# A change to a kernel

A Trainium2 kernel in raw Bass. Each change is traced through the code before it is run; then its result is given, and at the end why.

## The inputs

From the reference program:

~~~python
D_MODEL = 1024
BATCH = 1
SEQ = 512
DEPTH = 2
EPS = 1e-6
RWKV_HEADS = 8
RWKV_HEAD_DIM = 64
RWKV_DIM = RWKV_HEADS * RWKV_HEAD_DIM
DECAY_LORA = 64
AAA_LORA = 64
GATE_LORA = 160
RWKV_IN = 3 * RWKV_DIM + DECAY_LORA + AAA_LORA + GATE_LORA
GN_EPS = 64e-5
MLA_HEADS = 4
MLA_NOPE = 64
MLA_ROPE = 32
MLA_QK = MLA_NOPE + MLA_ROPE
MLA_V = 64
MLA_DIM = MLA_HEADS * MLA_V
Q_LORA = 192
KV_LORA = 128
MLA_IN = Q_LORA + KV_LORA + MLA_ROPE
ROPE_THETA = 10000.0
Q_BLOCK = 128
GMLP_GROUPS = 4
GMLP_GROUP_DIM = 64
GMLP_DIM = GMLP_GROUPS * GMLP_GROUP_DIM
CHUNK = 128
GMLP_IN = 2 * GMLP_DIM
N_IN = RWKV_IN + MLA_IN + GMLP_IN
D_MIX = RWKV_DIM + MLA_DIM + GMLP_DIM
MEM_TOKENS = 256
MEM_HEADS = 4
MEM_HEAD_DIM = 64
MEM_DIM = MEM_HEADS * MEM_HEAD_DIM
N_GROUPS = 4
EXPERTS_PER_GROUP = 8
N_EXPERTS = N_GROUPS * EXPERTS_PER_GROUP
TOP_K = 2
D_EXPERT = 512
MOE_BLOCK = 128
kernel_name = 'hybrid_rwkv7_mla_gmlp_memxattn_hmoe'
~~~

The reference program's inputs, by name, type and shape:

~~~text
x: float32 [1, 512, 1024]
mem: float32 [1, 256, 1024]
positions: int32 [1, 512]
norm_mix_g: float32 [2, 1024]
w_in: float32 [2, 1024, 2688]
shift_mu: float32 [2, 1824]
rwkv_w0: float32 [2, 512]
rwkv_w_up: float32 [2, 64, 512]
rwkv_a0: float32 [2, 512]
rwkv_a_up: float32 [2, 64, 512]
rwkv_g_up: float32 [2, 160, 512]
rwkv_k_k: float32 [2, 512]
rwkv_k_a: float32 [2, 512]
rwkv_r_k: float32 [2, 8, 64]
rwkv_ln_g: float32 [2, 512]
rwkv_ln_b: float32 [2, 512]
mla_q_norm_g: float32 [2, 192]
mla_w_uq: float32 [2, 192, 384]
mla_kv_norm_g: float32 [2, 128]
mla_w_ukv: float32 [2, 128, 512]
mla_q_g: float32 [2, 96]
mla_k_g: float32 [2, 96]
gmlp_v_norm_g: float32 [2, 256]
gmlp_ws: float32 [2, 4, 128, 128]
gmlp_b: float32 [2, 4, 128]
w_out: float32 [2, 1024, 1024]
mem_norm_g: float32 [1024]
mem_w_kv: float32 [1024, 512]
mem_k_g: float32 [64]
norm_mem_g: float32 [2, 1024]
mem_w_q: float32 [2, 1024, 256]
mem_q_g: float32 [2, 64]
mem_w_o: float32 [2, 256, 1024]
norm_ffn_g: float32 [2, 1024]
moe_w_group: float32 [2, 1024, 4]
moe_b_group: float32 [2, 4]
moe_w_expert: float32 [2, 1024, 32]
moe_b_expert: float32 [2, 32]
moe_w1: float32 [2, 32, 1024, 512]
moe_w3: float32 [2, 32, 1024, 512]
moe_w2: float32 [2, 32, 512, 1024]
~~~

## The kernel

This version passes the check below. Parts that the changes do not touch are left out, as marked.

~~~python
import numpy as np
import concourse.bass as bass
from concourse import mybir
from contextlib import ExitStack
F32 = mybir.dt.float32
I32 = mybir.dt.int32
ALU = mybir.AluOpType
ACT = mybir.ActivationFunctionType
AX = mybir.AxisListType.X
P = 128
DEPTH, SEQ, D = 2, 512, 1024
NT = SEQ // P
KD = D // P
MEM = 256
RC = 4
RH, RN = 8, 64
HEADS = 4
QK, NOPE, HALF = 96, 64, 16
NG, NE, EPG = 4, 32, 8
DE = 512
HM = DE // P
CAP = 64
# ... lines 23 to 44 left out
        self.sem, self.n = sem, 0
    def on(self, eng):
        def step(ins):
            self.n += 1
            ins.then_inc(self.sem, 1)
            eng.wait_ge(self.sem, self.n)
        return step
def build(nc, xT_d, memT_d, pos_d, inv_d, colp_d, memcol_d, w_in_d, lora_d, gup_d, gup2_d, wuq_d, wukv_d, wsT_d,
          gb_d, w_out_d, wkv_d, wm_d, wr_d, br_d, we_d, out_d):
    ctx = ExitStack()
    with ctx:
        ys_d = nc.dram_tensor("expert_rows", (NE * CAP, D), F32, kind="Internal").ap()
        def sb(name, shape, dt=F32):
            return ctx.enter_context(nc.sbuf_tensor(name, shape, dt))
        stage = []
        held = [ExitStack()]
        def sem(name):
            stage.append(held[0].enter_context(nc.semaphore(name)))
            return stage[-1]
# ... lines 64 to 81 left out
        B = [ctx.enter_context(nc.psum_tensor(f"bank{i}", [P, 512], F32)) for i in range(8)]
        xT = sb("xT", [P, KD, SEQ])
        hT = sb("hT", [P, KD, SEQ])
        ring = sb("ring", [P, 6, 4096])
        arena = sb("arena", [P, 10880])
        ident = sb("ident", [P, P])
        ones_mean = sb("ones_mean", [P, P])
        ones = sb("ones", [P, P])
        head_sum = sb("head_sum", [P, P])
        head_mean = sb("head_mean", [P, P])
# ... lines 92 to 99 stand in the diff
        slot0 = sb("slot0", [P, NE])
        epsc = sb("epsc", [P, 3])
# ... lines 102 to 108 left out
        wr = sb("wr", [P, KD, NG + NE])
        brb = sb("brb", [P, NG + NE])
# ... lines 111 to 115 left out
        small = sb("small", [P, 640])
        smalli = sb("smalli", [P, 64], I32)
        rT = arena[:, 0:2048].rearrange("p (c t) -> p c t", c=RC)
        kT = arena[:, 2048:4096].rearrange("p (c t) -> p c t", c=RC)
# ... lines 120 to 128 left out
        def ring_view(unit, first, n):
            return ring[:, unit, first:first + n]
# ... lines 131 to 147 left out
        vch, ach, gch = Chain(s_vc), Chain(s_ac), Chain(s_gp)
# ... lines 149 to 152 left out
        with nc.Block() as block:
# ... lines 154 to 163 left out
            def _(eng):
                g = gch.on(eng)
                def fill(t, v):
                    g(eng.memset(t, v))
                def keep(t, pattern, base, cm, op, other):
                    g(eng.affine_select(out=t, in_=t, compare_op=op, fill=other, base=base, pattern=pattern,
                                        channel_multiplier=cm))
# ... lines 171 to 182 left out
                keep(mask4[:, 1, :], [[1, P]], 0, -1, ALU.is_gt, 0.0)
                keep(mask4[:, 2, :], [[1, P]], 0, -1, ALU.is_ge, 0.0)
# ... lines 185 to 199 stand in the diff
                        fill(head_pick[64 * e:64 * e + 64, c, 2 * c + e:2 * c + e + 1], 1.0)
                fill(scan_keep[:, :], 1.0)
# ... lines 202 to 299 left out
        vch, ach, gch = Chain(s_vc), Chain(s_ac), Chain(s_gp)
        s_par = layer_sem("params_loaded")
        s_sq, s_sqd = layer_sem("squares"), layer_sem("squares_summed")
        s_rt, s_h = layer_sem("norm_root"), layer_sem("h_ready")
# ... lines 304 to 307 left out
        s_e = [layer_sem(f"expert_weights{u}") for u in range(6)]
        with nc.Fori(0, DEPTH) as layer:
# ... lines 310 to 409 left out
            with nc.Block() as block:
# ... lines 411 to 580 left out
                def _(eng):
# ... lines 582 to 625 left out
                    for i in range(NT):
# ... lines 627 to 631 left out
                        last.then_inc(s_pj, 1)
# ... lines 633 to 643 stand in the diff
            Stmp = ring_view(4, 1024, 256).rearrange("p (c t) -> p c t", c=RC)
            STb = [ap.rearrange("p (c t) -> p c t", c=RC) for ap in (ring_view(4, 3328, 512), h_flat[:, 3072:3584])]
            s_bz, s_wb, s_kv = sem("state_blocks_zeroed"), sem("tril_ak_v"), sem("state_kv")
# ... lines 647 to 665 stand in the diff
                    def outputs(n):
                        s, tok = n % 2, slice(n * P, (n + 1) * P)
                        for c in range(RC):
# ... lines 669 to 672 left out
                            for m, Z in ((3, fours(Vt[s])), (2, fours(flat(Um)))):
                                for e in range(2):
                                    rows = slice(64 * e, 64 * e + 64)
                                    last = nc.tensor.matmul(B[6 + s][rows, o], Z[:, c, rows],
                                                            big[s][:, 2 * c + e, m, :], start=n == 0 and m == 3,
# ... lines 678 to 684 stand in the diff
                            for q, src in enumerate((vT, BT, kT)):
# ... lines 686 to 746 stand in the diff
                                                        Vt[s][:, h * 64:(h + 1) * 64], start=True, stop=True)
                            last.then_inc(s_wb, 1)
                        for s in range(2):
                            n = n0 + s
                            tok = slice(n * P, (n + 1) * P)
                            eng.wait_ge(s_xa, levels + 20 + 2 * (s + 1))
                            if n:
                                eng.wait_ge(s_stc, n)
# ... lines 755 to 776 left out
                            if n < NT - 1:
                                for h in range(RH):
                                    rows = slice(64 * (h % 2), 64 * (h % 2) + 64)
# ... lines 780 to 783 left out
                        outputs(n0 + 1)
                @block.gpsimd
# ... lines 786 to 807 stand in the diff
                        for s in range(2):
                            n = n0 + s
                            eng.wait_ge(s_u, n + 1)
                            eng.activation(flat(Um), B[2][:, :], ACT.Copy).then_inc(s_uc, 1)
                            if s:
                                eng.wait_ge(s_y, n)
                                eng.activation(rT[:, :, (n - 1) * P:n * P], fours(B[6][:, :]),
                                               ACT.Copy).then_inc(s_yc, 1)
                        eng.wait_ge(s_y, n0 + 2)
                        eng.activation(rT[:, :, (n0 + 1) * P:(n0 + 2) * P], fours(B[7][:, :]),
                                       ACT.Copy).then_inc(s_yc, 1)
                @block.vector
                def _(eng):
                    v = vch.on(eng)
                    k = 0
# ... lines 823 to 862 stand in the diff
                                eng.wait_ge(s_w, n)
                                eng.wait_ge(s_wbc, n + 1)
# ... lines 865 to 876 left out
                            for e in range(2):
                                rows = slice(64 * e, 64 * e + 64)
# ... lines 879 to 1400 left out
            GE = 4
            GS = GE * CAP
            selg = [arena[:, 4096 + 1024 * z:5120 + 1024 * z].rearrange("p (i s) -> p i s", i=NT) for z in range(2)]
            xgg = [hT[:, 4 * z:4 * z + 4, :].rearrange("p c t -> p (c t)").rearrange("p (k s) -> p k s", k=KD)
# ... lines 1405 to 1407 left out
            hid = [arena[:, 7680 + 256 * u:7936 + 256 * u].rearrange("p (m s) -> p m s", m=HM) for u in range(2)]
# ... lines 1409 to 1414 stand in the diff
                                    for z in range(5)]
            rankm = arena[:, 10512:10656].rearrange("p (e i) -> p e i", i=NT)
            rank = arena[:, 10656:10784].rearrange("p (i n) -> p i n", i=NT)
            gmax, gsum, m1, m2, ratio, gate1, gate2, idx, slot = [small[:, 4 * z:4 * z + 4] for z in range(9)]
            eg, goh, gt = [small[:, 64 + 16 * z:80 + 16 * z].rearrange("p (i n) -> p i n", i=NT) for z in range(3)]
            gates = em
            cntf = small[:, 128:160]
# ... lines 1422 to 1430 stand in the diff
            s_sel, s_g, s_ua = sem("selection"), sem("gathered"), sem("up_half_done")
            s_xg, s_mu, s_hr, s_th = sem("tokens_ready"), sem("up_done"), sem("up_copied"), sem("up_flipped")
# ... lines 1433 to 1435 left out
            def bc(ap, n):
                return ap.unsqueeze(2).to_broadcast([P, NT, n])
            def row(ap, n):
                return ap.unsqueeze(1).to_broadcast([P, NT, n])
            with nc.Block() as block:
                @block.sync
                def _(eng):
                    for j in range(3):
                        load_unit(eng, 1, j, 1, s_e[3 + j])
# ... lines 1445 to 1458 stand in the diff
                            kk = 4 * (z % 2) + k
# ... lines 1460 to 1472 left out
                    last.then_inc(s_rk, 1)
# ... lines 1474 to 1479 stand in the diff
                                       ACT.Copy).then_inc(s_htc, 1)
# ... lines 1481 to 1485 left out
                def _(eng):
# ... lines 1487 to 1493 stand in the diff
                        v(eng.tensor_tensor(out, src, bc(best, n), ALU.is_ge))
# ... lines 1495 to 1500 left out
                    eng.sem_inc(s_gd, 1)
# ... lines 1502 to 1509 left out
                    eng.sem_inc(s_rt2, 1)
                    v(eng.tensor_tensor(ratio, m2, m1, ALU.subtract))
                    eng.sem_inc(s_ed, 1)
# ... lines 1513 to 1519 left out
                    v(eng.tensor_scalar(tmp, M, 1e5, -1e5, ALU.mult, ALU.add))
# ... lines 1521 to 1556 stand in the diff
                        last = nc.tensor.matmul(B[0][CAP * half:CAP * half + CAP, :], sel0[:, i, :],
# ... lines 1558 to 1577 left out
            def pe_up_half(u, x, half, bank):
                for k in range(4 * half, 4 * half + 4):
                    for j in range(2):
                        last = nc.tensor.matmul(bank[CAP * j:CAP * j + CAP, :], x[:, k, :], up_w(u, j, k),
                                                start=k == 0, stop=k == KD - 1)
                return last
# ... lines 1584 to 1604 left out
            with nc.Block() as block:
                @block.sync
                def _(eng):
                    eng.sem_inc(s_yo[0], 32)
                    eng.sem_inc(s_yo[1], 32)
                    def turn(g, u, more):
                        z = u % 2
                        if more:
                            eng.wait_ge(s_ua, GE * g + (u + 1))
                            load_unit(eng, z, 0, GE * g + (u + 2), s_e[3 * z])
                            eng.wait_ge(s_mu, GE * g + (u + 1))
                            load_unit(eng, z, 1, GE * g + (u + 2), s_e[3 * z + 1])
                            eng.wait_ge(s_dn, GE * g + (u + 1))
                            load_unit(eng, z, 2, GE * g + (u + 2), s_e[3 * z + 2])
                        eng.wait_ge(s_ys, GE * g + (u + 3))
                        store_rows(eng, z, GE * g + u)
# ... lines 1621 to 1625 left out
                    for z in range(2):
# ... lines 1627 to 1648 stand in the diff
                            if u >= 2:
                                eng.wait_ge(s_xg, GE * g + (GE + u - 1))
                            pe_gather_k(1 - z, 2 * u, b_gather[u % 2])
                        eng.wait_ge(s_hr, GE * g + (u + 1))
                        pe_flip(b_flip[w], hr[w]).then_inc(s_th, 1)
                        if more:
                            pe_gather_k(1 - z, 2 * u + 1, b_gather[u % 2]).then_inc(s_g, 1)
                        eng.wait_ge(s_e[3 * w + 2], 32 * g + 16 * (u // 2 + 1))
# ... lines 1657 to 1669 stand in the diff
                        w = u % 2
                        eng.wait_ge(s_mu, GE * g + (u + 1))
                        eng.activation(hr[w], b_up[w][:, :], ACT.Copy).then_inc(s_hr, 1)
                        eng.wait_ge(s_th, GE * g + (u + 1))
                        eng.activation(sg[w], up_half(b_flip[w], 0), ACT.Silu).then_inc(s_sg, 1)
# ... lines 1675 to 1679 left out
                def _(eng):
                    eng.sem_inc(s_ys, 2)
                    select(eng, 0, rankm[:, 0:GE, :]).then_inc(s_sel, 1)
                    select(eng, 1, rankm[:, GE:2 * GE, :]).then_inc(s_sel, 1)
# ... lines 1684 to 1689 stand in the diff
                        eng.wait_ge(s_yo[w], 64 * g + 32 * (u // 2 + 1))
                        eng.tensor_copy(ysb[w], b_down[w][:, :]).then_inc(s_ys, 1)
                    def turn(g, z, u, more):
                        w = u % 2
                        eng.wait_ge(s_sg, GE * g + (u + 1))
                        eng.tensor_tensor(hid[w], sg[w], up_half(b_flip[w], 1), ALU.mult).then_inc(s_hd, 1)
                        if more:
                            eng.wait_ge(s_g, GE * g + (GE + u + 1))
                            eng.tensor_copy(xg_out(1 - z, u), b_gather[u % 2][:, :]).then_inc(s_xg, 1)
                            if u == 0:
                                select(eng, z, rankm[:, bass.ds(GE * (g + 2), GE), :]).then_inc(s_sel, 1)
                        rows_out(g, u)
# ... lines 1702 to 1742 left out
                                                 stop=True).then_inc(o_sem["add"], 1)
# ... lines 1744 to 1773 left out
                                eng.wait_ge(o_sem["add"], k + 1)
# ... lines 1775 to 1825 left out
    L = DEPTH
# ... lines 1827 to 1847 left out
    wr = np.concatenate([i["moe_w_group"], i["moe_w_expert"]], 2).reshape(L, 8, P, NG + NE).transpose(0, 2, 1, 3)
# ... lines 1849 to 1887 left out
~~~

## The check

Each version is built for the chip and then run in the instruction-level simulator with its race detector on. The run must end, and the outputs must be finite and agree with the reference within bounds. A version can fail by a data race, a semaphore race, a deadlock, NaN or inf, wrong values, a read of memory that it has not written, or a refusal by the build. The simulator fills memory that was never written with NaN and refuses most reads of bytes that still belong to an earlier tile.

## Change 1, to the kernel above

~~~diff
--- before.py
+++ after.py
@@ -92,8 +92,9 @@
         before = sb("before", [P, P])
         mask4 = sb("mask4", [P, 4, P])
         causal = sb("causal", [P, P])
-        pair1 = sb("pair1", [P, P])
-        lvl = sb("lvl", [P, 6, 64])
+        pair = sb("pair", [P, 32])
+        eye = sb("eye", [P, 64])
+        lvl = sb("lvl", [P, 5, 32])
         scan_keep = sb("scan_keep", [P, SEQ])
         head_pick = sb("head_pick", [P, RC, 32])
         slot_iota = sb("slot_iota", [P, SEQ])
@@ -185,15 +186,20 @@
                 keep(mask4[:, 3, :], [[1, P]], 0, -1, ALU.is_ge, 0.0)
                 fill(causal[:, :], 0.0)
                 keep(causal[:, :], [[-1, P]], 0, 1, ALU.is_ge, -BIG)
-                fill(pair1[:, :], 0.0)
-                v = pair1[:, :].rearrange("p (a b) -> p a b", b=2)[:, :, 0]
-                keep(v, [[-2, 64]], -1, 1, ALU.not_equal, 1.0)
-                fill(lvl[:, :, :], 1.0)
-                for L in range(6):
+                wide = arena[:, 0:384].rearrange("p (l t) -> p l t", l=6)
+                fill(wide[:, 5, :], 0.0)
+                keep(wide[:, 5, :], [[-2, 64]], -1, 1, ALU.not_equal, 1.0)
+                fill(wide[:, 0:5, :], 1.0)
+                for L in range(5):
                     b = 2 << L
-                    v = lvl[:, L, :].rearrange("p (a j) -> p a j", j=b)
+                    v = wide[:, L, :].rearrange("p (a j) -> p a j", j=b)
                     keep(v, [[-2 * b, 64 // b], [0, b]], 0, 1, ALU.is_ge, 0.0)
                     keep(v, [[2 * b, 64 // b], [0, b]], b, -1, ALU.is_gt, 0.0)
+                for R in (slice(0, 64), slice(64, P)):
+                    odd = slice(R.start // 2, R.stop // 2)
+                    g(eng.tensor_copy(lvl[R, :, :], wide[R, 0:5, odd]))
+                    g(eng.tensor_copy(pair[R, :], wide[R, 5, odd]))
+                    g(eng.tensor_copy(eye[R, :], ident[R, R]))
                 fill(head_pick[:, :, :], 0.0)
                 for c in range(RC):
                     for e in range(2):
@@ -633,11 +639,13 @@
                         if n in between:
                             between[n]()
             big = [ring[:, n, :].rearrange("p (h m t) -> p h m t", h=RH, m=4) for n in range(2)]
-            XL = [ring_view(2, 1024 * n, 1024).rearrange("p (h t) -> p h t", h=RH) for n in range(2)]
-            XU = [ring_view(2, 2048 + 1024 * n, 1024).rearrange("p (h t) -> p h t", h=RH) for n in range(2)]
+            XU = [ring_view(2, 1024 * n, 1024).rearrange("p (h t) -> p h t", h=RH) for n in range(2)]
+            XUc = ring_view(2, 2048, 1024).rearrange("p (h t) -> p h t", h=2 * RH)
+            XLc = ring_view(2, 3072, 1024).rearrange("p (h t) -> p h t", h=2 * RH)
             h_flat = hT[:, :, :].rearrange("p k t -> p (k t)")
             Vt, Bt, Kt = [[h_flat[:, 512 * (3 * n + q):512 * (3 * n + q) + 512] for n in range(2)] for q in range(3)]
-            T1 = [ring_view(4, 1280 + 1024 * n, 1024).rearrange("p (h t) -> p h t", h=RH) for n in range(2)]
+            T1c = ring_view(4, 1280, 512).rearrange("p (h t) -> p h t", h=2 * RH)
+            T1j = ring_view(4, 1792, 1024).rearrange("p (h t) -> p h t", h=2 * RH)
             Wm = [ap.rearrange("p (h t) -> p h t", h=RH) for ap in (ring_view(4, 0, 512), h_flat[:, 3584:4096])]
             Um = ring_view(4, 512, 512).rearrange("p (h t) -> p h t", h=RH)
             ST = ring_view(5, 0, 256).rearrange("p (c t) -> p c t", c=RC)
@@ -647,19 +655,35 @@
             s_wbc = sem("tril_ak_v_copied")
             s_tr, s_tc = sem("chunk_transposed"), sem("chunk_copied")
             s_g4, s_gm = sem("products_done"), sem("products_masked")
+            s_am, s_xi, s_xz = sem("products_kept"), sem("inverse_start_by_pool"), sem("inverse_zeroed")
             s_x0, s_xt, s_xc = sem("inverse_start"), sem("inverse_flipped"), sem("inverse_flip_copied")
-            s_xd = sem("inverse_flipped_by_dve")
+            s_xd, s_xe = sem("inverse_flipped_by_dve"), sem("inverse_diagonal_copied")
             s_t1, s_tm, s_u1, s_xa = sem("level_a"), sem("level_a_masked"), sem("level_b"), sem("level_added")
             s_w, s_wc, s_u, s_uc = sem("w_done"), sem("w_copied"), sem("u_done"), sem("u_copied")
             s_y, s_yc, s_st, s_stc = sem("y_done"), sem("y_copied"), sem("state_done"), sem("state_kept")
-            def odd4(ap, L):
+            HALVES = (slice(0, 64), slice(64, P))
+            def odd(ap, L):
                 return ap.rearrange("p h (a two j) -> p h a two j", two=2, j=2 << L)[:, :, :, 1, :]
+            def odd1(ap, L):
+                return ap.rearrange("p (a two j) -> p a two j", two=2, j=2 << L)[:, :, 1, :]
+            def packed(ap, L):
+                return ap.rearrange("p (h a j) -> p h a j", h=4, j=2 << L)
+            def packed1(ap, L):
+                return ap.rearrange("p (a j) -> p a j", j=2 << L)
             def four(ap):
                 return ap.rearrange("p (h t) -> p h t", h=4)
             def quarter(ap, q):
-                return ap[q // 2][:, 4 * (q % 2):4 * (q % 2) + 4, :]
-            def level_rows(L):
-                return slice(0, 64) if L == 5 else slice(0, P)
+                return ap[:, 4 * q:4 * q + 4, :]
+            def start_block(eng, step, s):
+                for R in HALVES:
+                    step(eng.tensor_tensor(even(XLc[R, RH * s:RH * s + RH, :]), even(big[s][R, :, 0, R]),
+                                           pair[R, :].unsqueeze(1).to_broadcast([64, RH, 32]), ALU.mult))
+                x = even(XLc[:, RH * s:RH * s + RH, :])
+                return eng.tensor_tensor(x, x, even1(eye[:, :]).unsqueeze(1).to_broadcast([P, RH, 32]), ALU.add)
+            def even(ap):
+                return ap.rearrange("p h (a two) -> p h a two", two=2)[:, :, :, 0]
+            def even1(ap):
+                return ap.rearrange("p (a two) -> p a two", two=2)[:, :, 0]
             with nc.Block() as block:
                 @block.tensor
                 def _(eng):
@@ -678,7 +702,25 @@
                                                             stop=m == 2)
                         last.then_inc(s_y, 1)
                     for n0 in (0, 2):
-                        flips, turned, levels = 8 * (n0 // 2), 16 * (n0 // 2), 24 * (n0 // 2)
+                        flips, turned, levels = 4 * (n0 // 2), 16 * (n0 // 2), 24 * (n0 // 2)
+                        if n0:
+                            eng.wait_ge(s_wbc, 2)
+                            eng.wait_ge(s_stc, 2)
+                        for s in range(2):
+                            n = n0 + s
+                            tok = slice(n * P, (n + 1) * P)
+                            for c in range(RC):
+                                g = RH * n + 2 * c
+                                if g >= 4:
+                                    eng.wait_ge(s_gm, g - 2)
+                                    eng.wait_ge(s_am, g - 2)
+                                for m, (lt, rt) in enumerate(((AT, BT), (kT, AT), (BT, rT), (kT, rT))):
+                                    for e in range(2):
+                                        rows = slice(64 * e, 64 * e + 64)
+                                        last = nc.tensor.matmul(B[2 + (g + e) % 4][:, m * P:(m + 1) * P],
+                                                                lt[rows, c, tok], rt[rows, c, tok], start=True,
+                                                                stop=True)
+                                last.then_inc(s_g4, 1)
                         for s in range(2):
                             n = n0 + s
                             tok = slice(n * P, (n + 1) * P)
@@ -686,61 +728,57 @@
                                 i = 3 * n + q
                                 if i >= 2:
                                     eng.wait_ge(s_tc, i - 1)
-                                if n0 and q == 0 and s == 0:
-                                    eng.wait_ge(s_wbc, 2)
-                                    eng.wait_ge(s_stc, 2)
                                 for c in range(RC):
                                     last = nc.tensor.transpose(B[i % 2][:, c * P:(c + 1) * P], src[:, c, tok],
                                                                ident[:, :])
                                 last.then_inc(s_tr, 1)
-                            for h in range(RH):
-                                g = RH * n + h
-                                rows = slice(64 * (h % 2), 64 * (h % 2) + 64)
-                                if g >= 4:
-                                    eng.wait_ge(s_gm, g - 3)
-                                bank = B[2 + g % 4]
-                                a_, b_ = AT[rows, h // 2, tok], BT[rows, h // 2, tok]
-                                k_, r_ = kT[rows, h // 2, tok], rT[rows, h // 2, tok]
-                                for m, (lt, rt) in enumerate(((a_, b_), (k_, a_), (b_, r_), (k_, r_))):
-                                    last = nc.tensor.matmul(bank[:, m * P:(m + 1) * P], lt, rt, start=True, stop=True)
-                                last.then_inc(s_g4, 1)
-                        eng.wait_ge(s_x0, n0 + 2)
+                        eng.wait_ge(s_tc, 3 * n0 + 6)
+                        eng.wait_ge(s_gm, RH * n0 + 2 * RH)
                         if n0:
                             eng.wait_ge(s_yc, 2)
-                        for q in range(4):
-                            for h in range(4):
-                                last = nc.tensor.transpose(B[4 + (q + 2) % 4][:, h * P:(h + 1) * P],
-                                                           quarter(XL, q)[:, h, :], ident[:, :])
-                            last.then_inc(s_xt, 1)
-                        eng.wait_ge(s_tc, 3 * n0 + 6)
-                        for L in range(6):
-                            m = level_rows(L)
+                        for L in range(5):
                             for q in range(4):
                                 if L:
                                     eng.wait_ge(s_xa, levels + 4 * (L - 1) + q + 1)
-                                if L == 5:
-                                    for h in range(4):
-                                        last = nc.tensor.transpose(B[4 + q][:, h * P:(h + 1) * P],
-                                                                   quarter(XU, q)[:, h, :], ident[:, :])
-                                    last.then_inc(s_xt, 1)
-                                if L == 0:
-                                    eng.wait_ge(s_xc, flips + q + 1)
-                                for h in range(4):
-                                    last = nc.tensor.matmul(B[q][m, h * P:(h + 1) * P],
-                                                            big[q // 2][:, 4 * (q % 2) + h, 0, m],
-                                                            quarter(XU, q)[:, h, :], start=True, stop=True)
+                                else:
+                                    eng.wait_ge(s_x0, n0 + q // 2 + 1)
+                                for i in range(4):
+                                    for R in HALVES:
+                                        last = nc.tensor.matmul(packed1(B[q][R, i * 32:(i + 1) * 32], L),
+                                                                big[q // 2][R, 4 * (q % 2) + i, 0, R],
+                                                                odd1(XUc[R, 4 * q + i, :], L), start=True, stop=True)
                                 last.then_inc(s_t1, 1)
                             for q in range(4):
                                 eng.wait_ge(s_tm, levels + 4 * L + q + 1)
-                                if 1 <= L <= 4:
+                                if L:
                                     eng.wait_ge(s_xd, turned + 4 * (L - 1) + q + 1)
-                                else:
-                                    eng.wait_ge(s_xc, flips + 4 + (q + 1 if L else 0))
-                                for h in range(4):
-                                    last = nc.tensor.matmul(B[4 + q][m, h * P:(h + 1) * P],
-                                                            quarter(XL, q)[m, h, m],
-                                                            quarter(T1, q)[m, h, :], start=True, stop=True)
+                                for i in range(4):
+                                    for R in HALVES:
+                                        last = nc.tensor.matmul(B[4 + q][R, i * 32:(i + 1) * 32], XLc[R, 4 * q + i, :],
+                                                                T1c[R, 4 * q + i, :], start=True, stop=True)
                                 last.then_inc(s_u1, 1)
+                        for q in range(4):
+                            s = q // 2
+                            eng.wait_ge(s_xa, levels + 16 + q + 1)
+                            eng.wait_ge(s_xe, n0 + s + 1)
+                            for i in range(4):
+                                last = nc.tensor.transpose(B[4 + q][0:64, i * 64:(i + 1) * 64],
+                                                           XU[s][0:64, 4 * (q % 2) + i, 0:64], ident[0:64, 0:64])
+                            last.then_inc(s_xt, 1)
+                            for i in range(4):
+                                last = nc.tensor.matmul(B[q][0:64, i * 64:(i + 1) * 64],
+                                                        big[s][64:128, 4 * (q % 2) + i, 0, 0:64],
+                                                        XU[s][64:128, 4 * (q % 2) + i, 64:128], start=True, stop=True)
+                            last.then_inc(s_t1, 1)
+                        for q in range(4):
+                            eng.wait_ge(s_tm, levels + 20 + q + 1)
+                            eng.wait_ge(s_xc, flips + q + 1)
+                            for i in range(4):
+                                last = nc.tensor.matmul(B[4 + q][0:64, i * 64:(i + 1) * 64], XLc[0:64, 4 * q + i, :],
+                                                        T1j[0:64, 4 * q + i, :], start=True, stop=True)
+                            last.then_inc(s_u1, 1)
+                        if n0 == 0:
+                            eng.wait_ge(s_xz, 1)
                         for s in range(2):
                             for h in range(RH):
                                 last = nc.tensor.matmul(B[s][:, h * 64:(h + 1) * 64], big[s][:, h, 1, :],
@@ -786,22 +824,43 @@
                 def _(eng):
                     eng.memset(STb[0], 0.0).then_inc(s_bz, 1)
                     eng.memset(STb[1], 0.0).then_inc(s_bz, 1)
+                    g = gch.on(eng)
+                    for n0 in (0, 2):
+                        if n0:
+                            eng.wait_ge(s_xa, 24)
+                        for R in HALVES:
+                            g(eng.tensor_copy(XLc[R, :, :].rearrange("p h (a two) -> p h a two", two=2)[:, :, :, 1],
+                                              eye[R, :].rearrange("p (a two) -> p a two", two=2)[:, :, 1]
+                                              .unsqueeze(1).to_broadcast([64, 2 * RH, 32])))
+                        eng.wait_ge(s_am, RH * n0 + RH)
+                        start_block(eng, g, 0).then_inc(s_xi, 1)
+                        if n0 == 0:
+                            eng.memset(XU[0][64:128, :, 0:64], 0.0)
+                            eng.memset(XU[1][64:128, :, 0:64], 0.0).then_inc(s_xz, 1)
                 @block.scalar
                 def _(eng):
                     for n0 in (0, 2):
                         if n0:
                             eng.wait_ge(s_y, n0)
+                        for n in (n0, n0 + 1):
+                            for h in range(RH):
+                                g = RH * n + h
+                                eng.wait_ge(s_g4, g // 2 + 1)
+                                eng.activation(big[n % 2][:, h, 0, :], B[2 + g % 4][:, 0:P], ACT.Copy).then_inc(s_am, 1)
                         for i in range(3 * n0, 3 * n0 + 6):
                             dst = (Vt, Bt, Kt)[i % 3][(i // 3) % 2]
                             eng.wait_ge(s_tr, i + 1)
                             eng.activation(dst, B[i % 2][:, :], ACT.Copy).then_inc(s_tc, 1)
+                        for s in range(2):
+                            eng.wait_ge(s_xa, 24 * (n0 // 2) + 12 + 2 * (s + 1))
+                            for R in HALVES:
+                                last = eng.activation(XU[s][R, :, R.start:R.start + 32],
+                                                      XUc[R, RH * s:RH * s + RH, 0:32], ACT.Copy)
+                            last.then_inc(s_xe, 1)
                         for q in range(4):
-                            eng.wait_ge(s_xt, 4 * n0 + q + 1)
-                            eng.activation(quarter(XU, q), four(B[4 + (q + 2) % 4][:, :]),
+                            eng.wait_ge(s_xt, 2 * n0 + q + 1)
+                            eng.activation(quarter(XLc, q)[0:64], four(B[4 + q][0:64, 0:256]),
                                            ACT.Copy).then_inc(s_xc, 1)
-                        for q in range(4):
-                            eng.wait_ge(s_xt, 4 * n0 + 4 + q + 1)
-                            eng.activation(quarter(XL, q), four(B[4 + q][:, :]), ACT.Copy).then_inc(s_xc, 1)
                         for s in range(2):
                             eng.wait_ge(s_wb, n0 + s + 1)
                             eng.activation(flat(Wm[s]), B[s][:, :], ACT.Copy).then_inc(s_wbc, 1)
@@ -823,40 +882,57 @@
                     for n0 in (0, 2):
                         if n0:
                             eng.wait_ge(s_y, n0)
+                        def start_flip(s):
+                            return eng.transpose(XUc[:, RH * s:RH * s + RH, :].rearrange("p h t -> p (h t)"),
+                                                 XLc[:, RH * s:RH * s + RH, :].rearrange("p h t -> p (h t)"))
                         for s in range(2):
                             n = n0 + s
                             for h in range(RH):
                                 g = RH * n + h
-                                eng.wait_ge(s_g4, g + 1)
-                                eng.tensor_tensor(big[s][:, h, :, :],
-                                                  B[2 + g % 4][:, :].rearrange("p (m t) -> p m t", m=4),
-                                                  mask4[:, :, :], ALU.mult).then_inc(s_gm, 1)
-                            eng.wait_ge(s_gm, RH * (n + 1))
-                            v(eng.tensor_tensor(XL[s], big[s][:, :, 0, :],
-                                                pair1[:, :].unsqueeze(1).to_broadcast([P, RH, P]), ALU.mult))
-                            eng.tensor_tensor(XL[s], XL[s], ident[:, :].unsqueeze(1).to_broadcast([P, RH, P]),
-                                              ALU.add).then_inc(s_x0, 1)
+                                eng.wait_ge(s_g4, g // 2 + 1)
+                                eng.tensor_tensor(big[s][:, h, 1:4, :],
+                                                  B[2 + g % 4][:, P:4 * P].rearrange("p (m t) -> p m t", m=3),
+                                                  mask4[:, 1:4, :], ALU.mult).then_inc(s_gm, 1)
+                                if s and h == 5:
+                                    eng.wait_ge(s_xi, n0 // 2 + 1)
+                                    start_flip(0).then_inc(s_x0, 1)
+                        eng.wait_ge(s_am, RH * n0 + 2 * RH)
+                        v(start_block(eng, v, 1))
+                        start_flip(1).then_inc(s_x0, 1)
                         def turn_blocks(q):
                             eng.wait_ge(s_xa, k - 3 + q)
-                            eng.transpose(quarter(XL, q).rearrange("p h t -> p (h t)"),
-                                          quarter(XU, q).rearrange("p h t -> p (h t)")).then_inc(s_xd, 1)
-                        for L in range(6):
-                            m = level_rows(L)
-                            shape = [m.stop, 4, 32 >> L, 2 << L]
+                            eng.transpose(quarter(XLc, q).rearrange("p h t -> p (h t)"),
+                                          quarter(XUc, q).rearrange("p h t -> p (h t)")).then_inc(s_xd, 1)
+                        for L in range(5):
                             for q in range(4):
                                 k += 1
                                 eng.wait_ge(s_t1, k)
-                                eng.tensor_tensor(odd4(quarter(T1, q)[m], L), odd4(four(B[q][m, :]), L),
-                                                  lvl[m, L, :].rearrange("p (a j) -> p a j", j=2 << L)
-                                                  .unsqueeze(1).to_broadcast(shape), ALU.mult).then_inc(s_tm, 1)
+                                eng.tensor_tensor(quarter(T1c, q), four(B[q][:, 0:P]),
+                                                  lvl[:, L, :].unsqueeze(1).to_broadcast([P, 4, 32]),
+                                                  ALU.mult).then_inc(s_tm, 1)
                             for q in range(4):
                                 eng.wait_ge(s_u1, k - 3 + q)
-                                x = odd4(quarter(XU, q)[m], L)
-                                eng.tensor_tensor(x, odd4(four(B[4 + q][m, :]), L), x, ALU.add).then_inc(s_xa, 1)
-                                if L < 4 and q:
-                                    turn_blocks(q - 1)
+                                if L < 4:
+                                    x = odd(quarter(XUc, q), L)
+                                    eng.tensor_tensor(x, packed(B[4 + q][:, 0:P], L), x, ALU.add).then_inc(s_xa, 1)
+                                    if q:
+                                        turn_blocks(q - 1)
+                                    continue
+                                for R in HALVES:
+                                    last = eng.tensor_tensor(
+                                        XU[q // 2][R, 4 * (q % 2):4 * (q % 2) + 4, R.start + 32:R.stop],
+                                        four(B[4 + q][R, 0:P]), quarter(XUc, q)[R, :, 32:64], ALU.add)
+                                last.then_inc(s_xa, 1)
                             if L < 4:
                                 turn_blocks(3)
+                        for q in range(4):
+                            k += 1
+                            eng.wait_ge(s_t1, k)
+                            eng.tensor_copy(quarter(T1j, q)[0:64], four(B[q][0:64, 0:256])).then_inc(s_tm, 1)
+                        for q in range(4):
+                            eng.wait_ge(s_u1, k - 3 + q)
+                            eng.tensor_copy(XU[q // 2][0:64, 4 * (q % 2):4 * (q % 2) + 4, 64:128],
+                                            four(B[4 + q][0:64, 0:256])).then_inc(s_xa, 1)
                         for s in range(2):
                             n = n0 + s
                             if n:
@@ -1409,6 +1485,7 @@
             ysb = [arena[:, 8192 + 512 * u:8704 + 512 * u] for u in range(2)]
             sel0 = arena[:, 4096:4352].rearrange("p (i s) -> p i s", i=NT)
             xr0 = arena[:, 9216:9728]
+            lgT = arena[0:36, 9216:9728]
             xg0, spread = hT[:, 0, :], hT[:, 1, :]
             lg = arena[:, 9728:9872].rearrange("p (i n) -> p i n", i=NT)
             em, oh1, oh2, M, tmp = [arena[:, 9872 + 128 * z:10000 + 128 * z].rearrange("p (i n) -> p i n", i=NT)
@@ -1422,9 +1499,10 @@
             slots_i = [smalli[:, 4 * k:4 * k + 4] for k in range(2)]
             MORE = 2 * SEQ // CAP
             more_e, more_b, more_n = smalli[0:1, 16:16 + MORE], smalli[0:1, 32:32 + MORE], smalli[0:1, 48:49]
-            more_x, more_cum = cntf[0:1, :], small[0:1, 160:192]
+            more_x, more_cum, more_c = cntf[0:1, :], small[0:1, 160:192], small[0:1, 224:256]
             more_f, more_s = small[0:1, 192:192 + MORE], small[0:1, 208:208 + MORE]
-            more_t = arena[0:1, 4096:4096 + MORE * NE].rearrange("p (j e) -> p j e", e=NE)
+            more_t = arena[0:1, 9216:9216 + MORE * NE].rearrange("p (j e) -> p j e", e=NE)
+            s_lt, s_ltc = sem("logits_by_expert"), sem("logits_copied")
             s_lg, s_ht, s_htc = sem("logits"), sem("h_flipped"), sem("h_token_major")
             s_gd, s_ge2, s_rt2, s_rk = sem("group_logits"), sem("group_exps"), sem("chosen"), sem("ranks")
             s_ed, s_ee = sem("expert_difference"), sem("expert_ratio")
@@ -1445,14 +1523,17 @@
                 @block.tensor
                 def _(eng):
                     norm_spread(eng, 2)
-                    for i in range(NT):
-                        for k in range(KD):
-                            if i == 0:
-                                eng.wait_ge(s_h, 2 * KD + k + 1)
-                            last = nc.tensor.matmul(B[0][:, i * 36:(i + 1) * 36], hT[:, k, i * P:(i + 1) * P],
-                                                    wr[:, k, :], start=k == 0, stop=k == KD - 1)
-                    last.then_inc(s_lg, 1)
+                    for k in range(KD):
+                        eng.wait_ge(s_h, 2 * KD + k + 1)
+                        last = nc.tensor.matmul(B[0][0:36, :], wr[:, k, :], hT[:, k, :], start=k == 0, stop=k == KD - 1)
+                    last.then_inc(s_lt, 1)
                     for z in range(2 * NT):
+                        if z == 2:
+                            eng.wait_ge(s_ltc, 1)
+                            for i in range(NT):
+                                last = nc.tensor.transpose(B[7][:, i * 36:(i + 1) * 36], lgT[:, i * P:(i + 1) * P],
+                                                           ident[0:36, 0:36])
+                            last.then_inc(s_lg, 1)
                         if z >= 4:
                             eng.wait_ge(s_htc, z - 3)
                         for k in range(4):
@@ -1474,6 +1555,8 @@
                 @block.scalar
                 def _(eng):
                     norm_root(eng, 2)
+                    eng.wait_ge(s_lt, 1)
+                    eng.activation(lgT, B[0][0:36, :], ACT.Copy).then_inc(s_ltc, 1)
                     for z in range(2 * NT):
                         eng.wait_ge(s_ht, z + 1)
                         eng.activation(htok[:, z // 2, 512 * (z % 2):512 * (z % 2) + 512], B[3 + z % 4][:, :],
@@ -1487,7 +1570,7 @@
                     v = vch.on(eng)
                     norm_scale(eng, 2, "g_ffn")
                     eng.wait_ge(s_lg, 1)
-                    v(eng.tensor_tensor(lg, B[0][:, 0:144].rearrange("p (i n) -> p i n", i=NT), row(brb[:, :], 36),
+                    v(eng.tensor_tensor(lg, B[7][:, 0:144].rearrange("p (i n) -> p i n", i=NT), row(brb[:, :], 36),
                                         ALU.add))
                     def first_max(src, n, best, out, t):
                         v(eng.tensor_reduce(best, src, AX, ALU.max))
@@ -1521,36 +1604,7 @@
                     v(eng.tensor_copy(rank, B[1][:, 0:128].rearrange("p (i n) -> p i n", i=NT)))
                     v(eng.tensor_tensor(rankm[:, 0:NE, :].rearrange("p e i -> p i e"), rank, tmp, ALU.add))
                     v(eng.memset(rankm[:, NE:NE + GE, :], -1e5))
-                    v(eng.tensor_tensor(gates, oh1, bc(gate1, NE), ALU.mult))
-                    v(eng.tensor_tensor(tmp, oh2, bc(gate2, NE), ALU.mult))
-                    v(eng.tensor_tensor(gates, gates, tmp, ALU.add))
-                    for k, (oh, gate) in enumerate(((oh1, gate1), (oh2, gate2))):
-                        v(eng.tensor_tensor(tmp, rank, oh, ALU.mult))
-                        v(eng.tensor_reduce(slot, tmp, AX, ALU.add))
-                        v(eng.tensor_scalar(idx, slot, float(CAP), None, ALU.is_lt))
-                        v(eng.tensor_tensor(gate, gate, idx, ALU.mult))
-                        v(eng.tensor_tensor(tmp, oh, row(slot0[:, :], NE), ALU.mult))
-                        v(eng.tensor_reduce(idx, tmp, AX, ALU.add))
-                        v(eng.scalar_tensor_tensor(out=slot, in0=slot, scalar=float(CAP - 1), in1=idx,
-                                                   op0=ALU.min, op1=ALU.add))
-                        v(eng.tensor_copy(slots_i[k], slot))
-                    v(eng.memset(more_x, 0.0))
-                    for b in range(1, SEQ // CAP):
-                        v(eng.scalar_tensor_tensor(out=more_x, in0=B[2][0:1, 0:NE], scalar=float(b * CAP), in1=more_x,
-                                                   op0=ALU.is_gt, op1=ALU.add))
-                    v(eng.tensor_tensor_scan(more_cum, scan_keep[0:1, 1:1 + NE], more_x, 0.0, ALU.mult, ALU.add))
-                    v(eng.tensor_copy(more_n, more_cum[:, NE - 1:NE]))
-                    v(eng.tensor_tensor(more_t, slot_iota[0:1, 0:MORE].unsqueeze(2).to_broadcast([1, MORE, NE]),
-                                        more_cum.unsqueeze(1).to_broadcast([1, MORE, NE]), ALU.is_ge))
-                    v(eng.tensor_reduce(more_f, more_t, AX, ALU.add))
-                    v(eng.tensor_scalar(more_f, more_f, float(NE - 1), None, ALU.min))
-                    v(eng.tensor_copy(more_e, more_f))
-                    v(eng.tensor_tensor(more_t, more_t, more_x.unsqueeze(1).to_broadcast([1, MORE, NE]), ALU.mult))
-                    v(eng.tensor_reduce(more_s, more_t, AX, ALU.add))
-                    v(eng.scalar_tensor_tensor(out=more_f, in0=more_s, scalar=-1.0, in1=slot_iota[0:1, 1:1 + MORE],
-                                               op0=ALU.mult, op1=ALU.add))
-                    v(eng.tensor_scalar(more_f, more_f, float(SEQ // CAP - 1), None, ALU.min))
-                    v(eng.tensor_copy(more_b, more_f))
+                    v(eng.tensor_copy(more_c, B[2][0:1, 0:NE]))
             def pe_gather0():
                 for i in range(NT):
                     for half in range(2):
@@ -1627,22 +1681,24 @@
                         eng.wait_ge(s_yo[z], 32 * (NE // 2 + 1))
                 @block.tensor
                 def _(eng):
-                    eng.wait_ge(s_sel, 1)
-                    for part in range(GE):
+                    def gather_part(part):
                         if part >= 2:
                             eng.wait_ge(s_xg, part - 1)
                         for k in (2 * part, 2 * part + 1):
                             last = pe_gather_k(0, k, b_gather[part % 2])
                         last.then_inc(s_g, 1)
-                    def turn(g, z, u, more):
+                    def tokens(z, u):
+                        return xgg[z][:, :, CAP * u:CAP * u + CAP]
+                    def first_half(g, z, u):
                         w = u % 2
-                        x = xgg[z][:, :, CAP * u:CAP * u + CAP]
+                        eng.wait_ge(s_e[3 * w], 32 * g + 16 * (u // 2 + 1))
+                        pe_up_half(w, tokens(z, u), 0, b_up[w]).then_inc(s_ua, 1)
+                    def turn(g, z, u, more, last):
+                        w = u % 2
                         if u == 0:
                             eng.wait_ge(s_xg, GE * g + GE)
-                        eng.wait_ge(s_e[3 * w], 32 * g + 16 * (u // 2 + 1))
-                        pe_up_half(w, x, 0, b_up[w]).then_inc(s_ua, 1)
                         eng.wait_ge(s_e[3 * w + 1], 32 * g + 16 * (u // 2 + 1))
-                        pe_up_half(w, x, 1, b_up[w]).then_inc(s_mu, 1)
+                        pe_up_half(w, tokens(z, u), 1, b_up[w]).then_inc(s_mu, 1)
                         if more:
                             if u == 0:
                                 eng.wait_ge(s_sel, g + 2)
@@ -1657,13 +1713,25 @@
                         eng.wait_ge(s_ys, GE * g + (u + 1))
                         eng.wait_ge(s_hd, GE * g + (u + 1))
                         pe_down(w, b_down[w]).then_inc(s_dn, 1)
+                        if u < GE - 1:
+                            first_half(g, z, u + 1)
+                        elif not last:
+                            eng.wait_ge(s_xg, GE * g + 2 * GE)
+                            first_half(g + 1, 1 - z, 0)
+                    eng.wait_ge(s_sel, 1)
+                    gather_part(0)
+                    gather_part(1)
+                    eng.wait_ge(s_xg, 2)
+                    first_half(0, 0, 0)
+                    gather_part(2)
+                    gather_part(3)
                     with eng.Fori(0, GROUPS // 2 - 1) as gg:
                         for z in range(2):
                             for u in range(GE):
-                                turn(2 * gg + z, z, u, True)
+                                turn(2 * gg + z, z, u, True, False)
                     for z in range(2):
                         for u in range(GE):
-                            turn(GROUPS - 2 + z, z, u, z == 0)
+                            turn(GROUPS - 2 + z, z, u, z == 0, z == 1)
                 @block.scalar
                 def _(eng):
                     def turn(g, u):
@@ -1684,6 +1752,37 @@
                     for part in range(GE):
                         eng.wait_ge(s_g, part + 1)
                         eng.tensor_copy(xg_out(0, part), b_gather[part % 2][:, :]).then_inc(s_xg, 1)
+                    v = vch.on(eng)
+                    v(eng.tensor_tensor(gates, oh1, bc(gate1, NE), ALU.mult))
+                    v(eng.tensor_tensor(tmp, oh2, bc(gate2, NE), ALU.mult))
+                    v(eng.tensor_tensor(gates, gates, tmp, ALU.add))
+                    for k, (oh, gate) in enumerate(((oh1, gate1), (oh2, gate2))):
+                        v(eng.tensor_tensor(tmp, rank, oh, ALU.mult))
+                        v(eng.tensor_reduce(slot, tmp, AX, ALU.add))
+                        v(eng.tensor_scalar(idx, slot, float(CAP), None, ALU.is_lt))
+                        v(eng.tensor_tensor(gate, gate, idx, ALU.mult))
+                        v(eng.tensor_tensor(tmp, oh, row(slot0[:, :], NE), ALU.mult))
+                        v(eng.tensor_reduce(idx, tmp, AX, ALU.add))
+                        v(eng.scalar_tensor_tensor(out=slot, in0=slot, scalar=float(CAP - 1), in1=idx,
+                                                   op0=ALU.min, op1=ALU.add))
+                        v(eng.tensor_copy(slots_i[k], slot))
+                    v(eng.memset(more_x, 0.0))
+                    for b in range(1, SEQ // CAP):
+                        v(eng.scalar_tensor_tensor(out=more_x, in0=more_c, scalar=float(b * CAP), in1=more_x,
+                                                   op0=ALU.is_gt, op1=ALU.add))
+                    v(eng.tensor_tensor_scan(more_cum, scan_keep[0:1, 1:1 + NE], more_x, 0.0, ALU.mult, ALU.add))
+                    v(eng.tensor_copy(more_n, more_cum[:, NE - 1:NE]))
+                    v(eng.tensor_tensor(more_t, slot_iota[0:1, 0:MORE].unsqueeze(2).to_broadcast([1, MORE, NE]),
+                                        more_cum.unsqueeze(1).to_broadcast([1, MORE, NE]), ALU.is_ge))
+                    v(eng.tensor_reduce(more_f, more_t, AX, ALU.add))
+                    v(eng.tensor_scalar(more_f, more_f, float(NE - 1), None, ALU.min))
+                    v(eng.tensor_copy(more_e, more_f))
+                    v(eng.tensor_tensor(more_t, more_t, more_x.unsqueeze(1).to_broadcast([1, MORE, NE]), ALU.mult))
+                    v(eng.tensor_reduce(more_s, more_t, AX, ALU.add))
+                    v(eng.scalar_tensor_tensor(out=more_f, in0=more_s, scalar=-1.0, in1=slot_iota[0:1, 1:1 + MORE],
+                                               op0=ALU.mult, op1=ALU.add))
+                    v(eng.tensor_scalar(more_f, more_f, float(SEQ // CAP - 1), None, ALU.min))
+                    v(eng.tensor_copy(more_b, more_f))
                     def rows_out(g, u):
                         w = u % 2
                         eng.wait_ge(s_dn, GE * g + (u + 1))
~~~

### Trace

1. Hunks in order.
   - Tables: `pair1` and the wide `lvl` become `pair` [P,32], `eye` [P,64] and `lvl` [P,5,32].
   - Setup: masks are built in `arena[:, 0:384]`, then copied by half.
   - Views: `XU`, `XUc`, `XLc` in ring unit 2; `T1c`, `T1j` in unit 4.
   - Semaphores `s_am`, `s_xi`, `s_xz`, `s_xe` and helpers are new.
   - PE: products come before flips; five levels run on 64-row halves, then a join.
   - Pool, ACT and DVE sides are rewritten to match.
   - Router: logits by expert in `B[0][0:36]`, `lgT`, flipped into B[7]; `more_c` and `more_t` are placed anew.
   - Expert PE: half 0 of the next turn is issued early; the slot and overflow chain moves into the expert block.

2. Tables. For level L, `wide` keeps rows 2ba <= p < 2ba+b, with b = 2<<L. Rows 64..127 need a >= 32/b, hence packed columns 32..63, which is `odd` for the upper half. For L=4, b=32 and a is 0 or 1: one block per half. `wide[:,5,:]` holds 1 where p = 2a+1, split the same way. All are Pool writes waited through `g`. Whether another setup engine uses `arena[:,0:384]` is in lines left out. SBUF need shrinks.

3. Layout. Unit 2: `XU` 0..2048, `XUc` 2048..3072, `XLc` 3072..4096. Unit 4: Wm 0..512, Um 512..1024, `Stmp` 1024..1280, `T1c` 1280..1792, `T1j` 1792..2816, STb 3328..3840. No overlap.

4. Is the missing mask on product 0 harmful? `big[...,0,:]` is now a plain ACT copy. At a level, out[i,t] sums big0[j,i]*XU[j,t] for j in t's odd block. Rows i in the even partner have i < j, so only valid lower entries enter; other rows are zeroed by `lvl`. The old DVE code also multiplied these unwanted entries by zero. The join takes `big[s][64:128, ..., 0, 0:64]`, which is all lower. The algebra holds.

5. Who fills `XLc`? Pool writes odd columns from `eye` for all 16 heads and waits. Pool (s=0) and DVE (s=1) write even columns through `start_block`: the pair product plus the diagonal. DVE waits `s_xi` before `start_flip(0)`, and that increment follows Pool's odd copies, so `start_flip(1)` is covered too. The 32x32 block transposes suffice while blocks are at most 32 wide; after L=3 they are exactly 32. L=4 writes straight into `XU`.

6. Is all of `XU` written? ACT fills the first 32 diagonal columns of each half, DVE the other 32, DVE the upper right, Pool's memset the lower left. PE waits `s_xe`, `s_xa` and, for the lower left, `s_xz`. Nothing later writes the lower left, so n0=2 still finds zeros.

7. Counts for n0=0. `s_x0` 1, 2; `s_t1`, `s_tm`, `s_u1`, `s_xa` each 5*4+4 = 24; `s_xd` 16; `s_xt`, `s_xc` 4; `s_xe` 2. ACT's `s_xa` thresholds are 14 and 16, after L=3 of the matching quarters. For n0=2, `levels` 24, `turned` 16, `flips` 4, ACT's `2*n0+q+1` = 5..8, Pool's `s_am` threshold 24. All agree with the producers. The old wait `levels + 20 + 2*(s+1)` still means the joined quarters.

8. Product banks. Pair g=4 writes banks 2, 3 after `s_gm`, `s_am` >= 2; g=14 writes banks 4, 5 after >= 12. Heads e=0 and e=1 have different row tiles but different banks. Before level 0, PE waits `s_gm` for all 16 heads and `s_tc` 6; ACT issues all its product copies ahead of those `s_tc` copies and is FIFO, so its bank reads are finished.

9. Could ACT and DVE meet in one product bank? ACT reads `B[2+g%4][:,0:P]`, DVE reads `B[2+g%4][:,P:4*P]`, both after `s_g4 >= g//2+1`, with nothing between them. The Trainium skill's PSUM page says even two reads of one bank and quadrant by different engines collide on the chip. As a data race it is two reads with disjoint destinations (m=0 against m=1..3), so no value depends on order. A checker of unordered accesses normally needs a write, but a bank check counting reads would report it. This stays the main open risk.

10. Level tiles. `B[q][R, ...]` uses (0,0) and (64,64) tiles: different row tiles, but different quadrants. The same PSUM page reports collisions for row tiles in one bank and quadrant, which this avoids, though the vendor wording is by bank. The join uses rows 64..127 into `B[q][0:64]` and rows 0..63 into `B[4+q][0:64]`, different banks.

11. Reuse across n0. `big` is rewritten by ACT and DVE only after `s_y` 2. Pool rewrites `XLc` after `s_xa` 24, which follows PE's last reads through `s_u1`. DVE rewrites `XUc` after `s_y` 2, which follows ACT's read through `s_xe`. Deadlock? DVE waits `s_xi` at head 13; `s_xi` needs `s_am` 8, whose products need only earlier `s_gm` and `s_am` counts. It closes.

12. Router. The matmul gives [36,512] in B[0], ACT copies it to `lgT`, four [36,128] transposes with `ident[0:36,0:36]` give [128,36] each. PE signals `s_lt` before z=0 and waits `s_ltc` at z=2; ACT copies `lgT` before its z loop, so no cycle. B[7] is outside the flip banks 3..6. `lgT` is fully written before use.

13. Moved chain. `more_t` takes 16*32 = 512 columns at 9216..9728, between `ysb` (ends 9216) and `lg` (9728), clear of live `selg`. `more_c` at small 224..256 is free of `more_s` (208..224) and saves the counts before B[2] is reused in the next block. Consumers of `slots_i` and `more_*` lie in lines left out.

14. Expert turns. `first_half(0,0,0)` reads k 0..3, filled by parts 0 and 1, after `s_xg` 2. For turn t+1, `b_up` was emptied when PE waited `s_hr` of turn t-1; weights for t+1 were loaded in sync turn t-1 behind an already raised `s_ua`. At u=3 the wait is `4g+8`; DVE's copy for part 3 needs from PE only work already issued before `pe_down`. The last turn skips. An open group in `b_up` is interleaved with gathers to other banks, so its written bits survive.

15. Weighing: all semaphore counts, coverage and algebra close. The riskiest new access is the concurrent ACT/DVE read of one product bank, with only the shared `s_g4` wait ahead of it; both are reads, and the later PE write is held by `s_gm` and `s_am`. The forecast is a pass, with a bank-conflict report as the main alternative.

Verdict before the run: it passes the check (chance of passing: 69 in 100).

### Result

The version failed with a data race.

~~~text
PsumBankConflict: PSUM bank conflict (core 0): Activation READ(bank2) and the earlier DVE READ(bank2) both use PSUM bank 2, partitions 0-31, and nothing orders them: the earlier instruction is DVE instruction #114 and engine Activation is only synchronized with DVE instructions through #113.
Prior Instruction I-2571 : DVE TensorTensor wait:S[products_done]>=1 out=[dt.float32@ring_set+128:[[24576, 128], [1, 384]]] in=[dt.float32@bank2_set+128:[[512, 128], [1, 384]], dt.float32@mask4_set+128:[[512, 128], [1, 384]]] op=AluOpType.mult  update:S[products_masked]++1
Current Instruction I-2428 : ACT Activation wait:S[products_done]>=1 out=[dt.float32@ring_set:[[24576, 128], [1, 128]]] in=[dt.float32@bank2_set:[[512, 128], [1, 128]], 0, 1, 0] func=ActivationFunctionType.Copy  update:S[products_kept]++1
~~~

## Trying a fix

Step 9 already found this: DVE I-2571 and ACT I-2428 both read bank 2 on `products_done` >= 1, and Activation is synchronized only through DVE #113, not #114. A repair can order each head's two reads; `s_am` already counts ACT's, so DVE can wait for it.

~~~diff
--- before.py
+++ after.py
@@ -891,4 +891,5 @@
                                 g = RH * n + h
                                 eng.wait_ge(s_g4, g // 2 + 1)
+                                eng.wait_ge(s_am, g + 1)
                                 eng.tensor_tensor(big[s][:, h, 1:4, :],
                                                   B[2 + g % 4][:, P:4 * P].rearrange("p (m t) -> p m t", m=3),
~~~

ACT raises `s_am` once per head in the same order, so `g + 1` names the copy of that very head, for all 32 heads. PE's `g - 2` waits still separate a bank's successive heads. ACT's copies wait only for PE and the shared `s_y`, never for DVE inside a pair's head loop, so no cycle appears. The remaining risk is a second fault in the levels, router or expert turns that this report hid; their bank reads look ordered. Chance of passing: 80 in 100.

The patched version failed with a data race.

~~~text
RaceCondition: Serialization hazard (Pool instruction with Q7 core 4 writing SBUF partitions 64-79 then Pool instruction with Q7 core 0 writing SBUF partitions 64-79): the earlier instruction is Pool instruction #76 and engine Pool is only synchronized with Pool instructions through #75 when the current instruction issues; two Q7 cores both reading, or both writing, the same 16 SBUF partitions at the same time can corrupt data and hang the Pool engine (seen on trn2 hardware). Make the Pool engine wait for the earlier instruction's completion before it issues the current one.
Earlier instruction:
I-2411 :  PL TensorTensor wait:S[pool_order_l]>=10 out=[dt.float32@ring_set+11264:[[24576, 128], [2, 256]]] in=[dt.float32@ring_set+11264:[[24576, 128], [2, 256]], dt.float32@eye_set:[[64, 128], [0, 8], [2, 32]]] op=AluOpType.add  update:S[inverse_start_by_pool]++1
Current instruction:
[cut]
~~~

### A second try, on top of the first

The first fault is gone, and another one that it hid now shows. I-2411, Pool #76, is the `ALU.add` closing `start_block(eng, g, 0)`: it writes `XLc` at ring offset 11264 = 2*4096 + 3072 over 128 partitions, so core 4 serves 64-79. The current instruction is cut. `memset(XU[0][64:128, :, 0:64], 0.0)` follows it directly in code with no wait; that operand starts at 64, so core 0 serves 64-79. The add raises `s_xi`, yet only DVE waits for it, while the chain's waits reach #75. Change 1 set this off by placing the memsets there. Pool has to wait for its own `s_xi`, ahead of both memsets. The second memset uses the same cores. At `n0` = 2 the wait for `s_xa` 24 already separates the copies from the add.

~~~diff
--- before.py
+++ after.py
@@ -836,4 +836,5 @@
                         start_block(eng, g, 0).then_inc(s_xi, 1)
                         if n0 == 0:
+                            eng.wait_ge(s_xi, 1)
                             eng.memset(XU[0][64:128, :, 0:64], 0.0)
                             eng.memset(XU[1][64:128, :, 0:64], 0.0).then_inc(s_xz, 1)
~~~

At `n0` = 0 the add makes `s_xi` 1, so Pool's wait ends when that instruction has completed and the two memsets start after it. The second increment comes later in Pool's own order, after `s_xa` 24, so it cannot race with this wait. The add needs nothing that waits for `s_xz`, so no deadlock arises. A further fault in the joins, router or expert turns may still be hidden, as this one was. Chance of passing: 79 in 100.

The patched version passed the check.

The run confirms that both reported faults are gone and shows no third; the patched version was not run on a chip. Both patches cure by ordering the accesses. DVE's read of a head now follows ACT's, so that overlap is given up, and the memsets follow the add. "never for DVE" holds only directly: ACT's later copies wait through PE for `s_gm`, without a cycle. No printed place needs the same mend.

## Why change 1 failed

The rule is that two different engines may not access one PSUM bank and quadrant unordered, reads included. The message enforces it and the PSUM page states it. ACT never waits for `s_gm`, and DVE waits for `s_am` only after its product reads, before `start_block(eng, v, 1)`; the other waits on these two counts are on PE and Pool. The kernel before the change had one reader, a DVE product over `mask4[:, :, :]`.

The second rule is that two Pool instructions in which different Q7 cores both write, or both read, the same 16 partitions need a wait between them. The cores are counted from the operand's start partition, so program order on Pool is not enough. Before the change this Pool block held only the two `STb` memsets, each already counted on `s_bz`.

A chip could be harmed too. The same page measured ACT and VectorE reads of one bank and quadrant raising `PSUM_COLLISION` with wrong data, in streams made to overlap. The second message reports its hazard as seen on trn2 hardware. This kernel on a chip: not run.

The trace in hindsight. Step 9 had the pair, the shared wait and the page's read-against-read rule, then went wrong: "A checker of unordered accesses normally needs a write". Nothing printed supports that, and "no value depends on order" contradicts the page, which reports colliding readers getting wrong data. Step 9 then called a fault certain from the code "the main open risk", and step 15 set it aside with "both are reads" and forecast a pass.

The second fault lay between steps 5 and 6. Step 5 has Pool's last write to `XLc`, step 6 has the memsets of the lower left, and neither asks which cores serve partitions 64 to 127 in each. Step 6 checks that PE waits for `s_xz`, but no wait ahead of the memsets. The increment on `XU[1]`'s memset alone is sound, since the same cores run `XU[0]`'s first, and the patched version keeps it.

The counts in step 7 and the bank-reuse order in step 8 hold on recount.

To carry over. When two engines access one PSUM bank, as ScalarE and VectorE do in an evacuation split between them, look for an order between the two accesses for each bank and quadrant; disjoint columns and the absence of a write do not excuse its lack. On Pool, compare the start partitions of neighbouring instructions: where they differ and the partitions overlap, look for a wait between the two.
